# A change to a kernel

A Trainium2 kernel in raw Bass. Each change is traced through the code before it is run; then its result is given, and at the end why.

## The inputs

From the reference program:

~~~python
D_MODEL = 1024
BATCH = 1
SEQ = 256
DEPTH = 2
N_A_LAYERS = DEPTH // 2
N_B_LAYERS = DEPTH - N_A_LAYERS
POOL_WINDOWS = (2, 4, 8, 16)
N_POOL_GROUPS = len(POOL_WINDOWS)
POOL_GROUP = D_MODEL // N_POOL_GROUPS
HEAD_DIM = 64
N_HEADS = D_MODEL // HEAD_DIM
MOBA_BLOCK = 256
MOBA_TOPK = 3
Q_BLOCK = 128
NUM_BUCKETS = 32
MAX_DISTANCE = 128
D_FF = -(-8 * D_MODEL // (3 * 256)) * 256
EPS = 1e-6
DEPTH_2 = 1
CTX_LEN = 256
GRID_W = 64
HG_HEADS = 4
HG_DK = 128
HG_DV = 128
HG_KEY_WIDTH = HG_HEADS * HG_DK
HG_WIDTH = HG_HEADS * HG_DV
HG_CHUNK = 16
CM_CHUNK = 128
CM_GROUPS = 4
CM_WIDTH = 512
CM_GROUP_DIM = CM_WIDTH // CM_GROUPS
ROWS_PER_CHUNK = CM_CHUNK // GRID_W
SPLIT_IDX = (HG_KEY_WIDTH, 2 * HG_KEY_WIDTH, 3 * HG_KEY_WIDTH, 3 * HG_KEY_WIDTH + HG_WIDTH,
             3 * HG_KEY_WIDTH + 2 * HG_WIDTH, 3 * HG_KEY_WIDTH + 2 * HG_WIDTH + 2 * CM_WIDTH)
D_IN = 3 * HG_KEY_WIDTH + 2 * HG_WIDTH + 2 * CM_WIDTH + 2 * D_MODEL
N_EXPERTS = 64
TOP_K = 8
def setup_inputs(seed=0):
    out = dict(first_inputs(seed))
    for name, value in second_inputs(seed + 1).items():
        if name != "x":
            out[name + "_2"] = value
    return out
def setup_inputs(seed=0):
    import zlib
    import numpy as np
    out = dict(_drawn_inputs(seed))
    spreads = {}
    factors = {'ctx_2': 4.952,
     'c_ctx_2': 5.013,
     'g_post_ffn_2': 4.032,
     'lb_logits_2': 6.733,
     'g_hgrn_out_2': 2.775,
     'cm_ln_b_2': 5.651}
    for name, (base, spread) in spreads.items():
        noise = np.random.default_rng([zlib.crc32(name.encode()), seed]).standard_normal(out[name].shape)
        drawn = base * np.exp(spread * noise) if base else spread * noise
        out[name] = jnp.asarray(drawn.astype(out[name].dtype))
    for name, factor in factors.items():
        out[name] = (out[name] * factor).astype(out[name].dtype)
    return out
~~~

## The kernel

This version passes the check below. Parts that the changes do not touch are left out, as marked.

~~~python
import math
from contextlib import ExitStack, contextmanager
import numpy as np
import concourse.bass as bass
from concourse import mybir
P = 128
T = 256
NT = T // P
D = 1024
KD = D // P
D_FF = 2816
HID = 256
FFN_UNITS = D_FF // HID
# ... lines 14 to 16 left out
ROW = D + EXPERTS
EXPERT_ROW = KD * 2 * HID + 2 * D
# ... lines 19 to 23 left out
SPAN = T + P
WINDOWS = (2, 4, 8, 16)
# ... lines 26 to 38 stand in the diff
for _q in range(10, 16):
    STEPS += [(True, _q), (False, 16 + _q)]
MAIN_AT = [STEPS.index((False, _p)) for _p in range(EXPERTS // 2)]
TABLE_AT = [_p + (EXPERTS // 2 if _spill else 0) for _spill, _p in STEPS]
SPILL_AT = [STEPS.index((True, _q)) for _q in range(SPILL // 2)]
FEAT = {}
_at = 0
for _name, _n in (("norm_mixer0", 8), ("norm_mixer1", 8), ("norm_ffn0", 8), ("norm_ffn1", 8), ("kv_norm", 8),
                  ("g_pre_mix", 8), ("g_pre_ffn", 8), ("g_hgrn", 1), ("b_ada", 48), ("b_spatial", 4), ("c", 16)):
# ... lines 48 to 52 left out
for _name, _n in (("pool_scale", 1024), ("final_norm", 1024), ("gt1_b", 1024), ("gt2_b", 1024), ("g_post_mix", 1024),
                  ("g_post_ffn", 1024), ("ln_g", 512), ("ln_b", 512), ("lb", 2048), ("b_router", 64)):
    ROWS[_name] = (_at, _at + _n)
    _at += _n
NROWS = _at
# ... lines 58 to 64 stand in the diff
SLOT = {}
_at = 0
for _name, _n in (("down", 256), ("row", 128), ("expert", 48)):
# ... lines 68 to 70 left out
def constants():
    u, t = np.arange(P)[:, None], np.arange(P)[None, :]
    c = np.zeros((P, NCONST), np.float32)
    def put(name, value):
        a, b = CONST[name]
        c[:value.shape[0], a:b] = value
    put("ident", (u == t).astype(np.float32))
    put("flip", (u == P - 1 - t).astype(np.float32))
    put("prefix", (u <= t).astype(np.float32))
    put("after", (u > t).astype(np.float32))
    put("before", (u < t).astype(np.float32))
    put("ones", np.ones((P, P), np.float32))
    mid = t // CHUNK * CHUNK + CHUNK // 2 - 1
    inner = ((u > mid) & (u <= t)).astype(np.float32) - ((u > t) & (u <= mid)).astype(np.float32)
    levels = [inner]
    for half in (CHUNK, 2 * CHUNK, 4 * CHUNK):
        m = t // (2 * half) * 2 * half + half
        levels.append(np.where(t < m, (u > t) & (u < m), (u >= m) & (u <= t)).astype(np.float32))
    put("levels", np.concatenate(levels, axis=1))
# ... lines 90 to 97 stand in the diff
        cnt = np.minimum(q + 1, w)
        pools.append(((s <= q) & (s > q - w)) / cnt.astype(np.float32) - (s == q))
    pool = np.stack(pools, 1).astype(np.float32)
    pool = np.concatenate([pool[:P].reshape(P, 4 * T), pool[P:, :, P:].reshape(P, 4 * P)], axis=1)
    causal = np.repeat((u <= t).astype(np.int32)[:, None, :], GLA_HEADS, axis=1).reshape(P, GLA_HEADS * P)
    n = T - 1 - np.arange(SPAN)
    exact = BUCKETS // 2
    far = np.maximum(n, exact).astype(np.float32)
# ... lines 106 to 112 stand in the diff
    def __call__(self, name, extra=0):
        v = self.n.get(name, 0) + extra
        return v if self.i is None else v + self.i * self.per.get(name, 0)
    def add(self, name, k=1):
        self.n[name] = self.n.get(name, 0) + k
    @contextmanager
    def loop(self, eng, times, per):
# ... lines 120 to 123 left out
            self.i = None
        for name, v in self.n.items():
# ... lines 126 to 132 stand in the diff
    AXX = mybir.AxisListType.X
    es = ExitStack()
    with es:
# ... lines 136 to 138 left out
        def place(start, *wanted):
            made = []
            for name, shape, *dt in wanted:
                n = 4 * int(np.prod(shape[1:]))
                assert start + n <= size, (name, start, n)
                made.append(nc.alloc_sbuf_tensor_at(name, shape, dt[0] if dt else f32, offset=slab_at + start))
                start += (n + 31) // 32 * 32
            return (*made, start)
# ... lines 147 to 157 stand in the diff
        pool_m, pool_s, oneh, rb, rv, _ = place(
            unit_end, ("pool_m", [P, 4 * T + 4 * P]), ("pool_s", [P, D]), ("oneh", [BUCKETS, SPAN]),
            ("rb", [BUCKETS, HEADS]), ("rv", [HEADS, SPAN]))
        q_even, q_odd, kT, v_tok, pt0, pt1, pr_odd, mx, rs, rr, att_end = place(
# ... lines 162 to 169 stand in the diff
        tail = (size - 4 * (2 * 512 + 2 * D) - 64) // 32 * 32
        s0, gt1, gt2, _ = place(
            tail, ("s0", [P, 2, 512]), ("gt1", [P, D]), ("gt2", [P, D]))
# ... lines 173 to 180 left out
        zf_c, _ = place(o_dir_at, ("zf_c", [P, 2, NT, 512]))
        zv_c, _ = place(ki_at, ("zv_c", [P, NT, 512]))
        lbr, gate_rows, ctx_tok, end = place(
            unit_end + 4 * D, ("lbr", [P, 2, 2, 512]), ("gate_rows", [P, 4, D]), ("ctx_tok", [P, NT, D]))
        assert end <= tail
        sgl, u_tok, end = place(phase, ("sgl", [P, NT, 512]), ("u_tok", [P, NT, CM]))
        assert end <= lbend
        vl, ga0, _ = place(xn_at, ("vl", [P, NT, CM]), ("ga0", [P, NT, 512]))
        sq, ga1, gb0, gb1, g_hi, g_lo, end = place(
# ... lines 190 to 192 left out
        squares, _ = place(lbend, ("squares", [P, D]))
        ln_g, ln_b, wst, st8, st8b, mean, end = place(
# ... lines 195 to 203 left out
        own_hi, end = place(tail + 4 * 1024 - two_weights, ("own_hi", [P, 6, 2 * PIECE]))
        own_lo, _ = place(0, ("own_lo", [P, 6, 2 * PIECE]))
        spill_w, end = place(2 * 4 * EXPERT_ROW, ("spill_w", [P, 2, EXPERT_ROW]))
        assert end <= 49152 * 2
        h_tok, end = place(routed, ("h_tok", [P, NT, ROW]))
        rows_in, _ = place(routed, ("rows_in", [P, 2, ROW]))
        slot_l, slot_at, weight_at, owner, w_slot, spilled, e_any, tmp32, counts, rest, wprod, slt, end = place(
# ... lines 211 to 214 left out
        squares_f, _ = place(routed, ("squares_f", [P, D]))
        y_hi, y_lo, _ = place(phase, ("y_hi", [P, D], f32r), ("y_lo", [P, D], f32r))
        gate_s, a_s, aT, to_tok, end = place(
            unit_end, ("gate_s", [P, HID]), ("a_s", [P, HID]), ("aT", [P, 2, P]), ("to_tok", [P, 2, T], f32r))
        assert end <= unit_end + 6144
        xT, tokens, keys, end = place(
            xn_at, ("xT", [P, KD, P]), ("tokens", [EXPERTS, T]), ("keys", [EXPERTS, 2, T]))
        assert end <= xn_at + 8192
        ps = es.enter_context(nc.psum_tensor("ps", [P, 8, 512], f32))
        scratch = nc.dram_tensor("bias_scratch", (HEADS, P, SPAN), f32, kind="Internal").ap()
        h_rows = nc.dram_tensor("h_rows", (T + 1, ROW), f32, kind="Internal").ap()
        def const(name, rows_=P):
            a, b = CONST[name]
            return cst[0:rows_, a:b]
# ... lines 229 to 234 left out
        ident = const("ident")
        def whole(k):
# ... lines 237 to 244 left out
        def sem(name):
            assert name not in names
            names.add(name)
            return es.enter_context(nc.semaphore(name))
        loaded = [sem(f"loaded{i}") for i in range(RAW // 2)]
        hi_ready, lo_ready, piece_used = sem("hi_ready"), sem("lo_ready"), sem("piece_used")
        g_free = sem("g_free")
        x_ready, rms_ready, xn_ready = sem("x_ready"), sem("rms_ready"), sem("xn_ready")
        t_done, h_hi, h_lo = sem("t_done"), sem("h_hi"), sem("h_lo")
        silu_ready, act_ready, act_t, act_hi = sem("silu_ready"), sem("act_ready"), sem("act_t"), sem("act_hi")
        dve_step, act_step, pool_step = sem("dve_step"), sem("act_step"), sem("pool_step")
        in_x, in_first, in_second, in_fin, in_gate, in_ctx, in_merge, in_router = (
            sem(f"in_{n}") for n in ("x", "first", "second", "fin", "gate", "ctx", "merge", "router"))
        zero_ready = sem("zero_ready")
        bias_mm, bias_rows, bias_out, bias_in = (sem(f"bias_{n}") for n in ("mm", "rows", "out", "in"))
# ... lines 260 to 267 stand in the diff
            sem(n) for n in ("sig_ready", "f_ready", "log_ready", "k_ready"))
        flip_mm, flip_ready = sem("flip_mm"), sem("flip_ready")
        ctx_sums, ctx_decays, ctx_keys_ready, ctx_state_mm, ctx_state_ready = (
            sem(f"ctx_{n}") for n in ("sums", "decays", "keys_ready", "state_mm", "state_ready"))
        (decay_sums, scan_transposed, decays_ready, decayed_ready, scan_weights_mm, scan_weights_ready, ats_zero,
         rest_sums, rest_decays, rest_keys_ready, state_mm, scan_out_mm, scan_tile_done, back_mm, scan_sum_ready) = (
            sem(n) for n in ("decay_sums", "scan_transposed", "decays_ready", "decayed_ready", "scan_weights_mm",
                             "scan_weights_ready", "ats_zero", "rest_sums", "rest_decays", "rest_keys_ready",
                             "state_mm", "scan_out_mm", "scan_tile_done", "back_mm", "scan_sum_ready"))
        side_free = sem("side_free")
        silu_g, gelu_r, gate_r = sem("silu_g"), sem("gelu_r"), sem("gate_r")
        (merge_squares, merge_rms, branch_a_ready, branch_a_t, branch_a_hi, branch_a_lo, layer_norm_ready, spatial_mm,
         branch_b_ready, branch_b_t, branch_b_hi, branch_b_lo) = (
            sem(n) for n in ("merge_squares", "merge_rms", "branch_a_ready", "branch_a_t", "branch_a_hi",
                             "branch_a_lo", "layer_norm_ready", "spatial_mm", "branch_b_ready", "branch_b_t",
                             "branch_b_hi", "branch_b_lo"))
        router_split, router_mm, logits_ready, scores_ready = (
            sem(n) for n in ("router_split", "router_mm", "logits_ready", "scores_ready"))
        sums_done = sem("sums_done")
        rstd_ready = sem("rstd_ready")
        y_squared = sem("y_squared")
        h_full = sem("h_full")
# ... lines 290 to 296 stand in the diff
        own_in = [sem(f"own_in{i}") for i in range(12)]
        rows_got = [sem(f"rows_got{i}") for i in range(2)]
        spill_in = [sem(f"spill_in{i}") for i in range(2)]
        rows_t, rows_t_act, rows_t_dve, w_slot_ready = (
            sem(n) for n in ("rows_t", "rows_t_act", "rows_t_dve", "w_slot_ready"))
        gu_half, gu_done, gate_ready_m, a_ready, a_turned, aT_ready, y_done, y_hi_ready, y_lo_ready, to_tok_ready = (
            sem(n) for n in ("gu_half", "gu_done", "gate_ready_m", "a_ready", "a_turned", "aT_ready", "y_done",
                             "y_hi_ready", "y_lo_ready", "to_tok_ready"))
# ... lines 305 to 312 stand in the diff
        def expert_gu(s, half, k):
# ... lines 314 to 322 left out
        UNITS_PER = {"piece": 12, "pe": 12, "fill": 2, "act": 4, "t": 2}
        def kc(d, t):
            return ex[:, 2 * d + t, :, :].rearrange("p h n -> p (h n)")
# ... lines 326 to 357 stand in the diff
                    sp.dma_start(tile[:, l, :], moe[e * P:(e + 1) * P, (l // 2) * 2 * PIECE:(l // 2 + 1) * 2 * PIECE]
# ... lines 359 to 368 stand in the diff
                sp.wait_ge(res_ready, t + 1)
                sp.dma_start(out[t * P:(t + 1) * P, :], x_tok[:, t, :]).then_inc(stored, 16)
            sp.wait_ge(stored, 16 * NT)
        @block.gpsimd
        def _(pool):
# ... lines 374 to 377 left out
            def shifted_lo():
                for k in range(KD):
                    pool.wait_ge(h_full, pos("full", k + 1))
                    nc.gpsimd.tensor_tensor(x_lo[:, k, :], whole(k), x_hi[:, k, :].bitcast(f32), ALU.subtract
                                            ).then_inc(h_lo, 1)
                pos.add("full", KD)
            nc.gpsimd.memset(eps[:, :], EPS).then_inc(zero_ready, 1)
            nc.gpsimd.memset(zero[:, :].bitcast(f32), 0.0).then_inc(zero_ready, 1)
            pool.wait_ge(in_first, 48)
            row(pool_s[:, :], "pool_scale").then_inc(in_second, 16)
# ... lines 388 to 393 stand in the diff
            shifted = bass.AP(tensor=scratch.tensor, offset=scratch.offset + P - 1,
# ... lines 395 to 401 left out
            pool.dma_start(ctx_tok[:, :, :], ctx.rearrange("(t p) d -> p t d", p=P)).then_inc(in_ctx, 16)
# ... lines 403 to 409 left out
            nc.gpsimd.tensor_tensor(lbr[:, :, 0, :], lbr[:, :, 0, :], lbr[:, :, 1, :], ALU.subtract).then_inc(lb_diff, 1)
            pool.wait_ge(gate_ready, 1)
            for g, dst in enumerate((gt1, gt2)):
                nc.gpsimd.tensor_tensor(dst[:, :], dst[:, :], gate_rows[:, g, :], ALU.add).then_inc(pool_step, 1)
                pool.wait_ge(pool_step, g + 1)
                nc.gpsimd.tensor_tensor(dst[:, :], dst[:, :], gate_rows[:, 2 + g, :], ALU.mult).then_inc(gates_done, 1)
# ... lines 416 to 420 left out
            pool.dma_start(wr[:, :, :].rearrange("p k e -> p (k e)"), w_router).then_inc(in_router, 16)
            row(br[:, :], "b_router").then_inc(in_router, 16)
            pool.dma_start(slt[:, :], slots_c).then_inc(in_router, 16)
            pool.dma_start(h_rows[T:T + 1, :].rearrange("o (a b) -> (o a) b", a=17), zero[0:17, 0:64].bitcast(f32)
# ... lines 425 to 432 stand in the diff
                for b in range(2):
# ... lines 434 to 454 left out
        def _(pe):
# ... lines 456 to 468 left out
            def piece():
                pe.wait_ge(lo_ready, pos("piece", 1))
                return pos.n.get("piece", 0) % RING
            def done(last):
                last.then_inc(piece_used, 1)
                pos.add("piece")
# ... lines 475 to 481 left out
            def chunk(hi, lo, kts=tuple(range(KD)), banks=None, waits=True):
# ... lines 483 to 487 left out
                for j in range(len(kts) // 2):
                    slot = piece()
# ... lines 490 to 498 left out
            def chunk_t(hi, lo):
# ... lines 500 to 502 left out
                for j in range(KD // 2):
                    slot = piece()
# ... lines 505 to 531 left out
            def gu(j):
# ... lines 533 to 535 left out
                slot = piece()
# ... lines 537 to 553 left out
            def last_down():
                slots = []
# ... lines 556 to 567 left out
            def down(fills):
                for j in range(2):
                    slot = piece()
# ... lines 571 to 612 left out
            for j in range(2):
                slot = piece()
                for g in range(2):
                    grp = 2 * j + g
                    for kk in range(2):
                        wait_h(2 * grp + kk)
                        for t in range(NT):
                            c = slice(g * 512 + kk * 256, g * 512 + (kk + 1) * 256)
                            last = three(ps[:, 2 * t + j, g * 256:(g + 1) * 256], x_hi[tok(2 * grp + kk, t)],
                                         x_lo[tok(2 * grp + kk, t)], w_hi[:, slot, c], w_lo[:, slot, c],
                                         kk == 0, kk == 1)
# ... lines 624 to 630 stand in the diff
            units(2, 3)
            pos.add("h", 8)
# ... lines 633 to 643 stand in the diff
            def scores(b):
# ... lines 645 to 667 left out
            def attend(b):
# ... lines 669 to 672 left out
                for i in range(4):
# ... lines 674 to 677 left out
                              start=True, stop=False)
# ... lines 679 to 714 stand in the diff
            for c in range(2):
                chunk(x_hi, x_lo, banks=(4 + c, 6 + c), waits=False)
            norm_t(version=XR_WO)
            pe.wait_ge(gate_ready, 1)
# ... lines 719 to 969 left out
        def _(act):
            pos = Pos()
            def step(ins):
                ins.then_inc(act_step, 1)
                pos.add("step")
                act.wait_ge(act_step, pos("step"))
# ... lines 976 to 991 stand in the diff
            def load_sqrt():
                step(nc.scalar.activation(warm[:, :], eps[:, :], ACT.Sqrt))
            def root(parts, version=None):
# ... lines 995 to 999 left out
                nc.scalar.activation(rms[:, :], ss[:, :], ACT.Sqrt, scale=1.0 / D, bias=eps[:, :]).then_inc(
# ... lines 1001 to 1094 left out
            nc.scalar.activation(csil[:, :, :].rearrange("p k c -> p (k c)"), vec("c"), ACT.Silu).then_inc(c_silu, 1)
# ... lines 1096 to 1100 left out
            norm_hi(x_hi, vec("norm_mixer1"), None, again=True)
            def after_chunks(k):
                for _ in range(k):
                    pos.add("pe", 4)
                    ahead()
            after_chunks(6)
            def exps(b):
                p0, p1 = probs(b)
                act.wait_ge(p_raw, 2 * b + 2)
                for n, pr in enumerate((p0, p1)):
                    for i in range(4):
                        c = 4 * n + i
                        nc.scalar.activation(pr[:, i, :], pr[:, i, :], ACT.Exp, bias=mx[:, b % 2, c:c + 1],
# ... lines 1114 to 1133 stand in the diff
            units(0, 4)
            act.wait_ge(in_ctx, 16)
# ... lines 1136 to 1139 left out
            act.wait_ge(h_lo, pos("h"))
# ... lines 1141 to 1199 left out
            ga_, _ = FEAT["g_hgrn"]
# ... lines 1201 to 1250 left out
        def _(dve):
            pos = Pos()
            def step(ins):
                ins.then_inc(dve_step, 1)
                pos.add("step")
                dve.wait_ge(dve_step, pos("step"))
            def prep(k):
# ... lines 1258 to 1264 stand in the diff
                prep(min(pos.n.get("pe", 0) + RING, N_PIECES) - hold - pos.n.get("piece", 0))
            def inverse():
                dve.wait_ge(rms_ready, pos("rms", 1))
                pos.add("rms")
                step(nc.vector.reciprocal(rstd[:, :], rms[:, :]))
            def inverse_shared():
                dve.wait_ge(rms_ready, pos("rms", 1))
                pos.add("rms")
                nc.vector.reciprocal(rstd[:, :], rms[:, :]).then_inc(rstd_ready, 1)
                pos.add("rstd")
                dve.wait_ge(rstd_ready, pos("rstd"))
# ... lines 1276 to 1354 left out
            def copy_fill(dst, transposed=False):
                b = pos.n["fill"] % 2
                pos.add("fill")
                dve.wait_ge(piece_used, pos("pe"))
# ... lines 1359 to 1364 left out
            ahead()
            dve.wait_ge(in_first, 48)
# ... lines 1367 to 1373 stand in the diff
                                             pool_s[:, :], ALU.mult))
                nc.vector.tensor_tensor(x_tok[:, t, :], x_tok[:, t, :], xn[:, t, :], ALU.add).then_inc(x_ready, 1)
            dve.wait_ge(bias_mm, 1)
            step(nc.vector.tensor_copy(rv[:, :], ps[0:HEADS, 4, 0:SPAN]))
            nc.vector.memset(rv[:, T:SPAN], -BIG).then_inc(bias_rows, 1)
# ... lines 1379 to 1387 stand in the diff
            ahead(2)
            norm_lo([(h2_hi, h2_lo, vec("kv_norm"), None)])
# ... lines 1390 to 1392 left out
            for dst, transposed in ((kT[:, 0:4, :], True), (kT[:, 4:8, :], True), (v_tok[:, :, 0:512], False),
                                    (v_tok[:, :, 512:], False)):
                pos.add("pe", 4)
                ahead(1)
                copy_fill(dst, transposed=transposed)
                ahead()
            for c in range(2):
                pos.add("pe", 4)
                ahead(1)
                copy_queries(c)
                ahead()
            def raw_scores(b):
                p0, p1 = probs(b)
                base = 3 * (b % 2)
                dve.wait_ge(s_done, b + 1)
                if b >= 2:
                    dve.wait_ge(pt_done, b - 1)
                for n, (pr, src, rel) in enumerate((
                        (p0, ps[:, base, :].rearrange("p (h k) -> p h k", h=4), bias[:, 4 * b:4 * b + 4, P:T]),
                        (p1, ps[:, base + 1:base + 3, :].rearrange("p a (h k) -> p (a h) k", h=2),
# ... lines 1413 to 1424 stand in the diff
                dve.wait_ge(p_exp, 8 * (b + 1))
                step(nc.vector.reciprocal(rr[:, :], rs[:, b % 2, :]))
# ... lines 1427 to 1433 stand in the diff
                nc.vector.tensor_copy(pt1[:, :, :], ps[:, 3 * (b % 2), :].rearrange("p (h q) -> p h q", h=4)
# ... lines 1435 to 1454 stand in the diff
                    step(ins)
                else:
                    ins.then_inc(mod_ready, 1)
            pos.add("pe", 4)
            ahead()
            dve.wait_ge(gate_mm, 1)
            step(nc.vector.tensor_copy(gt1[:, :], ps[:, 0:2, :].rearrange("p a b -> p (a b)")))
            nc.vector.tensor_copy(gt2[:, :], ps[:, 2:4, :].rearrange("p a b -> p (a b)")).then_inc(gate_ready, 1)
# ... lines 1463 to 1600 left out
            gh, _ = FEAT["g_hgrn"]
# ... lines 1602 to 1607 left out
            bs, _ = FEAT["b_spatial"]
# ... lines 1609 to 1622 left out
            for c in range(2):
                cols = slice(c * 512, (c + 1) * 512)
# ... lines 1625 to 1730 left out
            def take_rows(s):
                dve.wait_ge(rows_t, 2 * s + 2)
                nc.vector.tensor_copy(xT[:, 4:8, :].rearrange("p k c -> p (k c)"), ps[:, 3, :]).then_inc(rows_t_dve, 1)
                a, _ = SLOT["expert"]
# ... lines 1735 to 1753 left out
            def spill_tables():
# ... lines 1755 to 1760 left out
                r, _ = SLOT["row"]
# ... lines 1762 to 1795 left out
def kernel(**inputs):
    import concourse.bacc as _bacc
    from concourse.bass_utils import run_bass_kernel_spmd as _run
    nc, arrays, _ = assemble(_bacc, inputs)
    r = _run(nc, [arrays], core_ids=[0])
    return r.results[0]["out_dram"].reshape(1, T, D)
def stream_of(a):
    pieces = []
    def cols(w, c0, width=512):
        k = w.shape[0] // P
        part = w[:, c0:c0 + width].reshape(k // 2, 2, P, width)
        pieces.extend(part.transpose(0, 2, 1, 3).reshape(k // 2, P, 2 * width))
# ... lines 1808 to 1818 left out
    def ffn(layer):
        gu, down = a["w_gate_up"][layer], a["w_down"][layer]
        units([(gu, u * HID, D_FF + u * HID) for u in range(FFN_UNITS)], [(down, u * HID) for u in range(FFN_UNITS)])
# ... lines 1822 to 1833 stand in the diff
    w_in = a["w_in_2"][0]
# ... lines 1835 to 1848 left out
def experts_of(a):
    gu = a["w_expert_gu_2"][0].reshape(EXPERTS, KD, P, 2 * HID).transpose(0, 2, 1, 3).reshape(EXPERTS * P, KD * 2 * HID)
# ... lines 1851 to 1857 stand in the diff
        feat[:, lo:hi] = v.reshape(hi - lo, P).T
# ... lines 1859 to 1871 left out
    rows = np.zeros((1, NROWS), np.float32)
    for name, v in (("pool_scale", a["pool_scale"]), ("final_norm", a["final_norm"]),
# ... lines 1874 to 1876 left out
        lo, hi = ROWS[name]
# ... lines 1878 to 1884 stand in the diff
def assemble(bacc, inputs):
# ... lines 1886 to 1894 left out
~~~

## The check

Each version is built for the chip and then run in the instruction-level simulator with its race detector on. The run must end, and the outputs must be finite and agree with the reference within bounds. A version can fail by a data race, a semaphore race, a deadlock, NaN or inf, wrong values, a read of memory that it has not written, or a refusal by the build. The simulator fills memory that was never written with NaN and refuses most reads of bytes that still belong to an earlier tile. The race detector takes semaphore waits and drains, with what follows from them, as order. Queue order serves between TensorE's matmuls and transposes, except in the row-tile case below; on another engine it does not order a compute instruction's write after an earlier compute instruction's read, whatever the distance. It also counts as data races, when nothing orders them, two engines on one PSUM bank and 32-partition quadrant, reads included; two matmuls from different row tiles of one tiling mode into one bank and quadrant; and two Pool instructions in which different Q7 cores both read or both write the same 16 partitions, the cores being counted from each operand's start partition. A wait on an engine's compute instruction covers its earlier compute instructions. Most reads of SBUF or PSUM bytes last written under another tensor's name are refused, padding included.

## Change 1, to the kernel above

~~~diff
--- before.py
+++ after.py
@@ -26,13 +26,22 @@
 GLA_HEADS = 4
 CHUNK = 16
 CM = 512
-ADA_CHUNKS = 12
+ADA_GROUPS = ((0, 1, 2, 3), (6, 7, 8, 9), (4, 5, 10, 11))
+ADA_LOADS = KD * len(ADA_GROUPS)
 EPS = 1e-6
 BIG = 1e30
 ROUTED_SCALE = 2.5
 PIECE = 1024
 RAW = 12
 RING = 4
+BEFORE_KV = 1 + 3 * FFN_UNITS
+ADA_AT = [BEFORE_KV + 6 + 4 * _n + _i for _n in range(4) for _i in range(2)]
+ADA_AT += [ADA_AT[-1] + 1 + _i for _i in range(ADA_LOADS - len(ADA_AT))]
+def raw_piece(n):
+    load = n // 2
+    for at in ADA_AT:
+        load += at <= load
+    return 2 * load + n % 2
 STEPS = [(False, _p) for _p in range(6)]
 for _q in range(10):
     STEPS += [(True, _q), (False, 6 + 2 * _q), (False, 7 + 2 * _q)]
@@ -58,7 +67,7 @@
 CONST = {}
 _at = 0
 for _name, _n in (("ident", 128), ("flip", 128), ("prefix", 128), ("after", 128), ("before", 128), ("ones", 128),
-                  ("levels", 512), ("sel_lat", 128)):
+                  ("levels", 512)):
     CONST[_name] = (_at, _at + _n)
     _at += _n
 NCONST = _at
@@ -90,8 +99,7 @@
     pair = np.arange(EXPERTS // 2)[None, :]
     slots = np.concatenate([np.repeat(T - np.arange(T)[None, :], P, axis=0), np.repeat(u + 1, P, axis=1),
                             T - (2 * pair + (u >= SLOTS)), np.zeros((P, SPILL // 2))], axis=1).astype(np.float32)
-    r = np.arange(4)[:, None]
-    put("sel_lat", np.repeat((r % 2 == 0).astype(np.float32), P, axis=1))
+    select = np.repeat((u == 32 * np.arange(4)[None, :]).astype(np.float32), P, axis=1)
     s, q = np.arange(T)[:, None], np.arange(T)[None, :]
     pools = []
     for w in WINDOWS:
@@ -106,7 +114,7 @@
     large = exact + (np.log(far / exact) / math.log(MAX_DISTANCE / exact) * (BUCKETS - exact)).astype(np.int32)
     bucket = np.where(n < exact, n, np.minimum(large, BUCKETS - 1))
     buckets = ((np.arange(BUCKETS)[:, None] == bucket[None, :]) & (n >= 0)[None, :]).astype(np.float32)
-    return c, pool, causal, buckets, slots
+    return c, pool, causal, buckets, slots, select
 class Pos:
     def __init__(self):
         self.n, self.i, self.per = {}, None, {}
@@ -126,7 +134,7 @@
             d = v - start.get(name, 0)
             assert d == per.get(name, 0), (name, d)
             self.n[name] = v + d * (times - 1)
-def program(nc, stream, moe, x, ctx, feat, rows, consts, pool_c, slots_c, causal_c, buckets_c, rel_bias, w_router,
+def program(nc, stream, moe, x, ctx, feat, rows, consts, pool_c, slots_c, select_c, causal_c, buckets_c, rel_bias, w_router,
             w_spatial, out):
     f32, f32r, i32 = mybir.dt.float32, mybir.dt.float32r, mybir.dt.int32
     ALU, ACT = mybir.AluOpType, mybir.ActivationFunctionType
@@ -147,11 +155,10 @@
         raw, w_hi, w_lo, x_hi, x_lo, x_tok, xn_at = place(
             0, ("raw", [P, RAW, PIECE]), ("w_hi", [P, RING, PIECE], f32r), ("w_lo", [P, RING, PIECE], f32r),
             ("x_hi", [P, KD, T], f32r), ("x_lo", [P, KD, T], f32r), ("x_tok", [P, NT, D]))
-        (xn, cst, causal, ft, eps, zero, ss, rms, rstd, mod, gains, csil, ad, warm, phase) = place(
+        (xn, cst, causal, ft, eps, zero, ss, rms, rstd, mod, gains, csil, warm, phase) = place(
             xn_at, ("xn", [P, NT, D]), ("cst", [P, NCONST]), ("causal", [P, GLA_HEADS, P], i32), ("ft", [P, NFEAT]), ("eps", [P, 1]),
             ("zero", [P, P], f32r), ("ss", [P, 2]), ("rms", [P, 2]), ("rstd", [P, 2]), ("mod", [P, 48, 2]),
-            ("gains", [P, 3, KD]), ("csil", [P, KD, 2]), ("ad", [P, KD, 4], f32r),
-            ("warm", [P, 1]))
+            ("gains", [P, 3, KD]), ("csil", [P, KD, 2]), ("warm", [P, 1]))
         a_hi, a_lo, a_tok, sg, unit_end = place(
             phase, ("a_hi", [P, NT, HID], f32r), ("a_lo", [P, NT, HID], f32r), ("a_tok", [P, NT, HID]),
             ("sg", [P, NT, HID]))
@@ -162,8 +169,8 @@
             phase, ("q_even", [P, KD, T]), ("q_odd", [P, KD, T]), ("kT", [P, KD, T]), ("v_tok", [P, NT, D]),
             ("pt0", [P, 4, T]), ("pt1", [P, 4, P]), ("pr_odd", [P, 12 * P]), ("mx", [P, 2, 8]), ("rs", [P, 2, 8]),
             ("rr", [P, 8]))
-        h2_hi, h2_lo, _ = place(att_end, ("h2_hi", [P, KD, T], f32r), ("h2_lo", [P, KD, T], f32r))
-        ada_out, end = place(att_end, ("ada_out", [4, 6 * D]))
+        h2_hi, h2_lo, h2_end = place(att_end, ("h2_hi", [P, KD, T], f32r), ("h2_lo", [P, KD, T], f32r))
+        ad, select, ada_out, end = place(h2_end, ("ad", [P, KD, 32]), ("select", [P, 4, P]), ("ada_out", [P, 3, 512]))
         bias, _ = place(size - 4 * HEADS * T, ("bias", [P, HEADS, T]))
         assert end <= size - 4 * HEADS * T
         fin_g, _ = place(unit_end, ("fin_g", [P, D]))
@@ -260,8 +267,8 @@
         q_zero, s_done, p_raw, p_exp, p_ready, pt_done, pt0_ready, pt1_ready, pv_done, o_hi, o_lo = (
             sem(n) for n in ("q_zero", "s_done", "p_raw", "p_exp", "p_ready", "pt_done", "pt0_ready", "pt1_ready",
                              "pv_done", "o_hi", "o_lo"))
-        c_silu, ad_ready, ada_copied, mod_mm, mod_ready, gate_mm, gate_ready, gates_done = (
-            sem(n) for n in ("c_silu", "ad_ready", "ada_copied", "mod_mm", "mod_ready", "gate_mm", "gate_ready",
+        c_silu, ad_ready, ada_used, ada_copied, mod_mm, mod_ready, gate_mm, gate_ready, gates_done = (
+            sem(n) for n in ("c_silu", "ad_ready", "ada_used", "ada_copied", "mod_mm", "mod_ready", "gate_mm", "gate_ready",
                              "gates_done"))
         lb_diff, lb_ready = sem("lb_diff"), sem("lb_ready")
         sig_ready, f_ready, log_ready, k_ready = (
@@ -290,7 +297,7 @@
         res_ready, stored = sem("res_ready"), sem("stored")
         h_back, h_tok_ready, mask_ready, mask_t, comb_ready = (
             sem(n) for n in ("h_back", "h_tok_ready", "mask_ready", "mask_t", "comb_ready"))
-        rows_zero, rows_h, rows_comb = sem("rows_zero"), sem("rows_h"), sem("rows_comb")
+        rows_zero, rows_in_dram = sem("rows_zero"), sem("rows_in_dram")
         tokens_ready, slots_mm, slots_ready = sem("tokens_ready"), sem("slots_mm"), sem("slots_ready")
         counts_ready, base_mm, spilled_ready, spill_mm, spill_ready = (
             sem(n) for n in ("counts_ready", "base_mm", "spilled_ready", "spill_mm", "spill_ready"))
@@ -305,8 +312,7 @@
         moe_sum = sem("moe_sum")
         XR_POOL, XR_FFN0, XR_WO, XR_FFN1, XR_FIN, XR_MIX = 2, 4, 6, 8, 10, 12
         LOADS = stream.shape[0]
-        N_PIECES = 2 * LOADS
-        MOD_TILES = (*range(16), *range(24, 40))
+        N_PIECES = 2 * (LOADS - ADA_LOADS)
         Z0 = 2 * FFN_UNITS + 6
         BRANCHED = N_PIECES - 6 - 8
         S = len(STEPS)
@@ -326,32 +332,28 @@
         block = es.enter_context(nc.Block())
         @block.sync
         def _(sp):
-            def load(l, slot, free_at):
-                if free_at is not None:
-                    sp.wait_ge(lo_ready, free_at)
+            def load(l):
+                slot, before = l % (RAW // 2), l - RAW // 2
+                if before in ADA_AT:
+                    sp.wait_ge(ada_used, ADA_AT.index(before) + 1)
+                elif before >= 0:
+                    sp.wait_ge(lo_ready, 2 * (before + 1 - sum(at < before for at in ADA_AT)))
                 sp.dma_start(raw[:, 2 * slot:2 * slot + 2, :].rearrange("p a b -> p (a b)"),
                              stream[l]).then_inc(loaded[slot], 16)
             sp.dma_start(x_tok[:, :, :], x.rearrange("(t p) d -> p t d", p=P)).then_inc(in_x, 16)
             sp.dma_start(cst[:, :], consts).then_inc(in_first, 16)
             sp.dma_start(ft[:, :], feat).then_inc(in_first, 16)
             sp.dma_start(pool_m[:, :], pool_c).then_inc(in_first, 16)
-            half = RAW // 2
             sp.wait_ge(in_x, 16)
-            for l in range(2 * half):
-                load(l, l % half, None if l < half else 2 * (l - half) + 2)
-            whole = (LOADS - 2 * half) // half
-            with sp.Fori(0, whole) as i:
-                for j in range(half):
-                    load(i * half + (2 * half + j), j, i * RAW + (RAW + 2 * j + 2))
-            for l in range((2 + whole) * half, LOADS):
-                load(l, l % half, 2 * (l - half) + 2)
+            for l in range(LOADS):
+                load(l)
             def own(p):
                 for l in range(6):
                     tile, slot = (own_hi, own_lo)[p % 2], 6 * (p % 2) + l
                     if p == 0 and l == 0:
                         sp.wait_ge(piece_used, BRANCHED)
                     elif p == 1:
-                        sp.wait_ge(lo_ready, 2 * (LOADS - 1 - (LOADS - 1 - l) % 6) + 2)
+                        sp.wait_ge(lo_ready, N_PIECES - 2 * ((LOADS - 1 - l) % 6))
                     elif p >= 2 and l % 2 == 0:
                         sp.wait_ge((gu_half, gu_done, y_done)[l // 2], MAIN_AT[p - 2] + 1)
                     e = 2 * p + l % 2
@@ -359,10 +361,10 @@
                                  ).then_inc(own_in[slot], 16)
             own(0)
             sp.wait_ge(h_tok_ready, 2)
-            sp.dma_start(h_rows[0:T, 0:D].rearrange("(t p) d -> p t d", p=P), h_tok[:, :, 0:D]).then_inc(rows_h, 16)
+            sp.dma_start(h_rows[0:T, 0:D].rearrange("(t p) d -> p t d", p=P), h_tok[:, :, 0:D]).then_inc(rows_in_dram, 16)
             sp.wait_ge(comb_ready, 1)
             sp.dma_start(h_rows[0:T, D:ROW].rearrange("(t p) d -> p t d", p=P), h_tok[:, :, D:ROW]
-                         ).then_inc(rows_comb, 16)
+                         ).then_inc(rows_in_dram, 16)
             for p in range(1, EXPERTS // 2):
                 own(p)
             for t in range(NT):
@@ -388,6 +390,8 @@
             pool.dma_start(oneh[:, :], buckets_c).then_inc(in_second, 16)
             pool.dma_start(rb[:, :], rel_bias).then_inc(in_second, 16)
             pool.dma_start(causal[:, :, :].rearrange("p h k -> p (h k)"), causal_c).then_inc(in_second, 16)
+            pool.dma_start(select[:, :, :].rearrange("p j c -> p (j c)"), select_c).then_inc(in_second, 16)
+            nc.gpsimd.memset(ad[:, :, :], 0.0).then_inc(zero_ready, 1)
             pool.wait_ge(bias_rows, 1)
             pool.dma_start(scratch, rv[:, :].unsqueeze(1).to_broadcast([HEADS, P, SPAN])).then_inc(bias_out, 16)
             pool.wait_ge(bias_out, 16)
@@ -425,8 +429,7 @@
                            ).then_inc(rows_zero, 16)
             shifted_lo()
             pool.wait_ge(rows_zero, 16)
-            pool.wait_ge(rows_h, 16)
-            pool.wait_ge(rows_comb, 16)
+            pool.wait_ge(rows_in_dram, 32)
             def fetch_weights(q):
                 pool.wait_ge(spill_ready, 1)
                 pool.wait_ge(gu_done if q == 0 else y_done, 1 if q == 0 else SPILL_AT[q - 1] + 1)
@@ -624,7 +627,7 @@
                 done(last)
             pos.add("h", 8)
             pos.n["fill"] = 0
-            pe.wait_ge(in_second, 64)
+            pe.wait_ge(in_second, 80)
             pe.matmul(ps[0:HEADS, 4, 0:SPAN], rb[:, :], oneh[:, :], start=True, stop=True).then_inc(bias_mm, 1)
             pe.wait_ge(bias_rows, 1)
             norm_t(version=XR_POOL)
@@ -633,11 +636,31 @@
             norm_t()
             for _ in range(2):
                 chunk_t(h2_hi, h2_lo)
+            def modulation(loads):
+                for _ in range(loads):
+                    n = pos.n.get("ada", 0)
+                    pos.add("ada")
+                    g, k = n // KD, n % KD
+                    l = ADA_AT[n]
+                    slot = l % (RAW // 2)
+                    if k == 0 and g:
+                        pe.wait_ge(ada_copied, g)
+                    pe.wait_ge(loaded[slot], 16 * (l // (RAW // 2) + 1))
+                    for j in range(4):
+                        last = pe.matmul(ps[32 * j:32 * (j + 1), 7, :], ad[:, k, :],
+                                         raw[:, 2 * slot + j // 2, (j % 2) * 512:(j % 2 + 1) * 512], start=k == 0,
+                                         stop=k == KD - 1)
+                    last.then_inc(ada_used, 1)
+            pe.wait_ge(ad_ready, 1)
             for _ in range(2):
                 chunk(h2_hi, h2_lo)
+                if pos.n.get("ada", 0) == 0:
+                    pe.wait_ge(h_lo, pos("h", 16))
+                modulation(2)
             pos.add("h", 8)
             for _ in range(2):
                 chunk_t(x_hi, x_lo)
+                modulation(2)
             pos.add("h", 8)
             pe.wait_ge(g_free, pos("fill"))
             pe.wait_ge(q_zero, 2)
@@ -679,36 +702,23 @@
                     last = pe.matmul(ps[rows_, 6, c + P:c + T], v_tok[:, 1, h * DH:(h + 1) * DH],
                                      pt1[:, i, :], start=False, stop=True)
                 last.then_inc(pv_done, 1)
-            def modulation(c):
-                if c:
-                    pe.wait_ge(ada_copied, c)
-                for k in range(KD):
-                    if k % 2 == 0:
-                        slot = piece()
-                    cols = slice((k % 2) * 512, (k % 2 + 1) * 512)
-                    pe.matmul(ps[0:4, 7, :], ad[:, k, :], w_hi[:, slot, cols], start=k == 0, stop=False)
-                    last = pe.matmul(ps[0:4, 7, :], ad[:, k, :], w_lo[:, slot, cols], start=False, stop=k == KD - 1)
-                    if k % 2:
-                        done(last)
             scores(0)
             scores(1)
-            pe.wait_ge(ad_ready, 1)
             for b in range(4):
-                modulation(3 * b)
+                modulation(2)
                 transpose_probs(b)
-                modulation(3 * b + 1)
+                modulation(1)
                 attend(b)
-                modulation(3 * b + 2)
+                modulation(1)
                 if b < 2:
                     scores(b + 2)
-            pe.wait_ge(ada_copied, ADA_CHUNKS)
-            for m in MOD_TILES:
-                last = pe.transpose(ps[:, 7, 4 * m:4 * m + 4], ada_out[:, m * P:(m + 1) * P], ident[0:4, 0:4])
+            pe.wait_ge(ada_copied, 3)
+            for g, bank in ((0, 7), (1, 5)):
+                for o in range(4):
+                    last = pe.transpose(ps[:, bank, o * P:(o + 1) * P], ada_out[:, g, o * P:(o + 1) * P], ident)
             last.then_inc(mod_mm, 1)
-            for g, first in enumerate((2 * D, 5 * D)):
-                for c in range(2):
-                    last = pe.matmul(ps[:, 2 * g + c, :], const("sel_lat", 4),
-                                     ada_out[:, first + c * 512:first + (c + 1) * 512], start=True, stop=True)
+            for j in range(4):
+                last = pe.matmul(ps[:, j, :], select[:, j, :], ada_out[:, 2, :], start=True, stop=True)
             last.then_inc(gate_mm, 1)
             pe.wait_ge(mod_ready, 1)
             pe.wait_ge(o_lo, 4)
@@ -976,16 +986,17 @@
             def prep(k):
                 for _ in range(k):
                     n = pos.n.get("piece", 0)
+                    r = raw_piece(n)
                     if n % 2 == 0:
-                        at = n // 2 % (RAW // 2)
-                        times = n // RAW
+                        at = r // 2 % (RAW // 2)
+                        times = r // RAW
                         full = 16 * (times + 1)
                         if pos.i is not None:
                             full = full + pos.i * 16
                         act.wait_ge(loaded[at], full)
                     if pos.i is not None or n >= RING:
                         act.wait_ge(piece_used, pos("piece", 1 - RING))
-                    nc.scalar.activation(w_hi[:, n % RING, :], raw[:, n % RAW, :], ACT.Copy).then_inc(hi_ready, 1)
+                    nc.scalar.activation(w_hi[:, n % RING, :], raw[:, r % RAW, :], ACT.Copy).then_inc(hi_ready, 1)
                     pos.add("piece")
             def ahead(hold=0):
                 prep(min(pos.n.get("pe", 0) + RING, N_PIECES) - hold - pos.n.get("piece", 0))
@@ -1114,20 +1125,17 @@
                                              accum_out=rs[:, b % 2, c:c + 1]).then_inc(p_exp, 1)
             exps(0)
             for b in range(4):
-                after_chunks(1)
                 act.wait_ge(pt_done, b + 1)
                 if b:
                     act.wait_ge(pv_done, b)
                 base = 3 * (b % 2)
                 nc.scalar.activation(pt0[:, :, :], ps[:, base + 1:base + 3, :].rearrange("p a (h q) -> p (a h) q", h=2),
                                      ACT.Copy).then_inc(pt0_ready, 1)
-                after_chunks(1)
                 if b < 3:
                     exps(b + 1)
                 act.wait_ge(pv_done, b + 1)
                 nc.scalar.activation(x_hi[:, 2 * b:2 * b + 2, :],
                                      ps[:, 6, :].rearrange("p (k t) -> p k t", k=2), ACT.Copy).then_inc(o_hi, 1)
-                after_chunks(1)
             after_chunks(2)
             norm_hi(x_hi, vec("norm_ffn1"), None)
             root([x_tok[:, t, :] for t in range(NT)], XR_WO)
@@ -1258,7 +1266,7 @@
                 for _ in range(k):
                     n = pos.n.get("piece", 0)
                     dve.wait_ge(hi_ready, pos("piece", 1))
-                    nc.vector.tensor_tensor(w_lo[:, n % RING, :], raw[:, n % RAW, :],
+                    nc.vector.tensor_tensor(w_lo[:, n % RING, :], raw[:, raw_piece(n) % RAW, :],
                                             w_hi[:, n % RING, :].bitcast(f32), ALU.subtract).then_inc(lo_ready, 1)
                     pos.add("piece")
             def ahead(hold=0):
@@ -1367,7 +1375,7 @@
             norm_lo([(x_hi, x_lo, vec("norm_mixer0"), None)])
             pos.add("pe", 2)
             ahead()
-            dve.wait_ge(in_second, 64)
+            dve.wait_ge(in_second, 80)
             dve.wait_ge(piece_used, pos("pe"))
             for t in range(NT):
                 step(nc.vector.tensor_tensor(xn[:, t, :], ps[:, 2 * t:2 * t + 2, :].rearrange("p a b -> p (a b)"),
@@ -1379,9 +1387,8 @@
             norm_lo([(x_hi, x_lo, vec("norm_ffn0"), None)])
             inverse_shared()
             dve.wait_ge(c_silu, 1)
-            step(nc.vector.tensor_copy(ad[:, :, 0:2], csil[:, :, :]))
-            nc.vector.tensor_tensor(ad[:, :, 2:4], csil[:, :, :], ad[:, :, 0:2].bitcast(f32),
-                                    ALU.subtract).then_inc(ad_ready, 1)
+            dve.wait_ge(zero_ready, 3)
+            nc.vector.tensor_copy(ad[:, :, 0:2], csil[:, :, :]).then_inc(ad_ready, 1)
             units(2, 3)
             add_residual(1)
             norm_x(x_tok)
@@ -1413,12 +1420,10 @@
                          bias[:, 4 * b:4 * b + 4, :]))):
                     step(nc.vector.scalar_tensor_tensor(pr, src, DH ** -0.5, rel, ALU.mult, ALU.add))
                     nc.vector.reduce_max(mx[:, b % 2, 4 * n:4 * n + 4], pr, AXX, negate=True).then_inc(p_raw, 1)
-            def copy_modulation(c):
-                pos.add("pe", 4)
-                ahead(1)
-                dve.wait_ge(piece_used, pos("pe"))
-                nc.vector.tensor_copy(ada_out[:, c * 512:(c + 1) * 512], ps[0:4, 7, :]).then_inc(ada_copied, 1)
-                ahead()
+            def copy_modulation(g):
+                dve.wait_ge(ada_used, (g + 1) * KD)
+                nc.vector.tensor_copy(ada_out[:, g, :], ps[:, 7, :]).then_inc(ada_copied, 1)
+            copy_modulation(0)
             raw_scores(0)
             for b in range(4):
                 p0, p1 = probs(b)
@@ -1427,7 +1432,6 @@
                 step(nc.vector.tensor_tensor(p0, p0, rr[:, 0:4].unsqueeze(2).to_broadcast([P, 4, P]), ALU.mult))
                 nc.vector.tensor_tensor(p1, p1, rr[:, 4:8].unsqueeze(2).to_broadcast([P, 4, T]),
                                         ALU.mult).then_inc(p_ready, 1)
-                copy_modulation(3 * b)
                 dve.wait_ge(pt_done, b + 1)
                 if b:
                     dve.wait_ge(pv_done, b)
@@ -1435,20 +1439,21 @@
                                       ).then_inc(pt1_ready, 1)
                 if b < 3:
                     raw_scores(b + 1)
-                copy_modulation(3 * b + 1)
                 dve.wait_ge(o_hi, b + 1)
                 nc.vector.tensor_tensor(x_lo[:, 2 * b:2 * b + 2, :],
                                         ps[:, 6, :].rearrange("p (k t) -> p k t", k=2),
                                         x_hi[:, 2 * b:2 * b + 2, :].bitcast(f32), ALU.subtract).then_inc(o_lo, 1)
-                copy_modulation(3 * b + 2)
+                if b % 2:
+                    copy_modulation((b + 1) // 2)
             dve.wait_ge(mod_mm, 1)
             a, b_ = FEAT["b_ada"]
-            for m in (slice(0, 16), slice(24, 40)):
-                parts = ps[:, 7, 4 * m.start:4 * m.stop].rearrange("p (m c) -> p m c", c=4)
-                shape = [P, m.stop - m.start, 2]
-                step(nc.vector.tensor_tensor(mod[:, m, :], parts[:, :, 0:2],
-                                             ft[:, a + m.start:a + m.stop].unsqueeze(2).to_broadcast(shape), ALU.add))
-                step(nc.vector.tensor_tensor(mod[:, m, :], mod[:, m, :], parts[:, :, 2:4], ALU.add))
+            for bank, m in ((7, 0), (5, 24)):
+                parts = ps[:, bank, :].rearrange("p (o j r) -> p j o r", o=4, j=4)
+                for j in range(4):
+                    at = m + 4 * j
+                    step(nc.vector.tensor_tensor(
+                        mod[:, at:at + 4, :], parts[:, j, :, 0:2],
+                        ft[:, a + at:a + at + 4].unsqueeze(2).to_broadcast([P, 4, 2]), ALU.add))
             for n, (g, m, c) in enumerate((("g_pre_mix", 8, 0), ("g_pre_mix", 8, 1), ("g_pre_ffn", 32, 0))):
                 ins = nc.vector.scalar_tensor_tensor(gains[:, n, :], mod[:, m:m + 8, c], 1.0, vec(g), ALU.add, ALU.mult)
                 if n < 2:
@@ -1822,12 +1827,18 @@
     pw = a["pool_w"][0].reshape(2, 2, 2, P, 256)
     pieces.extend(pw.transpose(0, 3, 1, 2, 4).reshape(2, P, 1024))
     ffn(0)
+    w_ada = a["w_ada_2"][0].reshape(KD, P, 12, 512)
+    modulation = [w_ada[k][:, list(g)].reshape(P, 2, PIECE).transpose(1, 0, 2) for g in ADA_GROUPS for k in range(KD)]
+    def ada(n):
+        for _ in range(n):
+            pieces.extend(modulation.pop(0))
     for c in range(4):
         cols(a["w_kv"], c * 512)
+        ada(2 * (c >= 2))
     for c in range(2):
         cols(a["w_q"][0], c * 512)
-    for c in range(ADA_CHUNKS):
-        cols(a["w_ada_2"][0], c * 512)
+        ada(2)
+    ada(len(modulation))
     for c in range(2):
         cols(a["w_o"][0], c * 512)
     ffn(1)
@@ -1851,7 +1862,7 @@
     down = a["w_expert_down_2"][0].reshape(EXPERTS, 2, P, D).transpose(0, 2, 1, 3).reshape(EXPERTS * P, 2 * D)
     return np.concatenate([gu, down], axis=1)
 def layouts(a):
-    consts, pool, causal, buckets, slots = constants()
+    consts, pool, causal, buckets, slots, select = constants()
     feat = np.zeros((P, NFEAT), np.float32)
     def vec(name, v):
         lo, hi = FEAT[name]
@@ -1878,7 +1889,7 @@
         rows[0, lo:hi] = v.reshape(-1)
     return {
         "stream": stream_of(a), "moe": experts_of(a), "x": a["x"][0], "ctx": a["ctx_2"][0], "feat": feat, "rows": rows, "consts": consts,
-        "pool_c": pool, "slots_c": slots, "causal_c": causal, "buckets_c": buckets, "rel_bias": a["rel_bias"],
+        "pool_c": pool, "slots_c": slots, "select_c": select, "causal_c": causal, "buckets_c": buckets, "rel_bias": a["rel_bias"],
         "w_router": a["w_router_2"][0].reshape(KD, P, EXPERTS).transpose(1, 0, 2).reshape(P, KD * EXPERTS),
         "w_spatial": a["w_spatial_2"][0].transpose(2, 0, 1).reshape(P, GLA_HEADS * P),
     }
~~~

### Trace

1. Hunks in order.
   - Constants: `ADA_GROUPS`, `ADA_LOADS` = 24, `ADA_AT`, `raw_piece`; `sel_lat` goes and `select` comes.
   - Placement: `ad` becomes f32 [P,8,32]; `ad`, `select` and `ada_out` [P,3,512] follow `h2_lo`.
   - Semaphores: `ada_used` is new; `rows_h` and `rows_comb` merge into `rows_in_dram`.
   - `N_PIECES` drops the ada loads, and `MOD_TILES` goes.
   - SP: the loads are unrolled, waiting on `ada_used` or `lo_ready`.
   - Pool: a select DMA on `in_second` (80), a memset of `ad`, and a wait for 32 on the rows.
   - PE: `modulation(loads)` reads `raw` directly into bank 7, four quadrants; the transposes go to banks 7 and 5; the gates use `select`.
   - ACT and DVE: raw index through `raw_piece`; `after_chunks(1)` and the per-chunk copies are removed; `copy_modulation(g)` runs three times.
   - Host: the stream is reordered.

2. Load numbering. One pool load plus 11 units of 3 loads gives `BEFORE_KV` = 34. Each 512-column chunk is 4 pieces, or 2 loads. The chunks kv0 to kv2 take 34..39, ada 40,41; kv3 42,43, ada 44,45; q0 46,47, ada 48,49; q1 50,51, ada 52,53; then 16 ada loads 54..69; `w_o` begins at 70. `ADA_AT` gives 40,41,44,45,48,49,52,53,54..69, which is 24 entries. The host's `ada(2 * (c >= 2))`, `ada(2)` and `ada(len(modulation))` give the same order.

3. `raw_piece`. Piece 80 has load 40; 40 and 41 are skipped, giving load 42, which is kv3. Piece 92 has load 46; the entries 40,41,44,45,48,49,52,53 lift it to 54, and 54..69 lift it to 70. So pieces 92..95 lie in loads 70 and 71, the first `w_o` chunk.

4. Space. With `sel_lat` and the old `ad` gone, `xn_at` = 106496 and the block up to `warm` is 17088 bytes, so `phase` = 123584. The attention buffers are 45216, so `att_end` = 168800; `h2` adds 16384, giving 185184; 1024 + 2048 + 6144 gives 194400. With 16384 for `bias` the need is 210784, against 210400 before. The usable partition is about 208 KiB; the line that sets `size` is left out. The printed numbers show about 2,000 bytes to spare against that figure, so no refusal is shown.

5. Operands of the new matmul. `ad[:, k, :]` and `raw[...]` are both f32; the output is 32 partitions at 32j in bank 7. The Trainium skill's PSUM page says a first matmul clears the bits per bank and 32-partition quadrant, so the four `start=k == 0` groups do not erase each other. All use the same 128 rows, hence no row-tile conflict.

6. Who writes `ad`, `select` and `ada_out` before they are read? The memset raises `zero_ready` to 3, and DVE has `dve.wait_ge(zero_ready, 3)` before the copy, which raises `ad_ready`; PE waits for that. PE waits `in_second` for 80, covering the select DMA. `ada_out` is written whole on 128 partitions by the three copies, and PE has `pe.wait_ge(ada_copied, 3)`. Columns 2..31 of `ad` are zero, so no NaN enters.

7. Values. In the transpose, column o*128 + 32j + r holds chunk j, sub-tile o, row r. `parts[:, j, :, 0:2]` goes to `mod[:, at:at + 4, :]` with at = m + 4j: groups (0..3) and (6..9) give tiles 0..15 and 24..39. The `select` row 32j picks column 0, as `sel_lat` did with its hi and lo rows. The last group (4,5,10,11) gives 2D and 5D. The values agree.

8. Bank reuse. Bank 5 last held the b = 3 scores and transposes. ACT reads it for `pt0`, then raises `o_hi`, which DVE waits for before its last `ada_copied`; PE's wait for 3 covers that. The default banks of `chunk` are left out. `pe.wait_ge(h_lo, pos("h", 16))` precedes the first use of bank 7.

9. `rows_in_dram`: two DMAs on one semaphore, and the only printed wait is for 32, the full sum. The DMA page's caution about shared semaphores concerns smaller totals; 32 needs both complete.

10. Do the SP waits form a cycle? For l = 46, before = 40, so `ada_used` 1. For l = 60, before = 54, index 8, so `ada_used` 9. For l = 70, before = 64, index 8 + 10 = 18, so `sp.wait_ge(ada_used, ADA_AT.index(before) + 1)` asks for 19. SP issues loads in order, so load 70 also stands behind load 60.

11. When is load 70 first wanted? DVE's two query trips end with `pos.add("pe", 4)`, `ahead(1)`, `copy_queries(c)`, `ahead()`. At the end of q1, `pe` = 68 + 6*4 = 92; it is the same count on which the fill copies wait through `dve.wait_ge(piece_used, pos("pe"))`. The last `ahead()` calls `prep(min(92 + 4, N_PIECES) - piece)`, so DVE must form `w_lo` for pieces up to 95, and each waits on `hi_ready`. ACT's `after_chunks(6)` likewise ends with `ahead()` at 92, and there `act.wait_ge(loaded[at], full)` for piece 92 names load 70 (slot 4). Both stand before attention: ACT has not reached `exps(0)`, and DVE has not reached `copy_modulation(0)`.

12. Can PE raise `ada_used` to 19 without them? The first 8 ada loads are consumed in the chunk phase, so `ada_used` reaches 8. PE then does `scores(0)`, `scores(1)` and enters `modulation(2)` with n = 8: g = 1, k = 0, hence `pe.wait_ge(ada_copied, 1)`. That increment comes only from `copy_modulation(0)` on DVE, behind the `ahead()` of step 11. DVE waits for `hi_ready` from ACT; ACT waits for load 70; SP stands at load 60 wanting `ada_used` 9; PE waits for DVE.

13. Could a smaller lead escape it? Reaching piece 92 needs only `pe` of 89 or more, and after q1 it is 92. The ring condition, `piece_used` 89 for piece 92, is already met, so it does not change the order. In the old stream pieces 92..95 were the first modulation chunk, whose loads waited only on `lo_ready`; the lead was harmless there. Even if DVE made its first copy, n = 18 belongs to group 2, which needs `ada_copied` 2, after b = 1 of an attention that ACT cannot start.

14. Remaining: the removed `after_chunks(1)` waits ordered ACT's `x_hi` writes after PE's query chunks; `act.wait_ge(pt_done, b + 1)` now stands there and covers earlier PE work. The opening lines of `attend` are left out, so its wait for bank 6 is not judged.

15. Forecast: the circle SP → PE → DVE → ACT → SP is fixed by counts and arises on every schedule, before any output. The other places close or rest on unseen lines. The run should stop with all four queues waiting.

Verdict before the run: it deadlocks (chance of passing: 4 in 100).

### Result

The version deadlocked.

~~~text
DeadlockException: Deadlock detected!
simulate(): machine quiescent with 17 timeline(s) still parked — deadlock:
  core 0 I-2603: parked on SemWait { wait: SyncWait { sync_type: semaphore, id: 109, ant_name: Some("g_free"), wait_mode: sem_ge_imm, wait_value: Some(17), wait_reg: None }, receive_overhead_ns: 12 }
  core 0 I-296: parked on SemWait { wait: SyncWait { sync_type: semaphore, id: 149, ant_name: Some("ada_used"), wait_mode: sem_ge_imm, wait_value: Some(9), wait_reg: None }, receive_overhead_ns: 0 }
  core 0 I-784: parked on SemWait { wait: SyncWait { sync_type: semaphore, id: 110, ant_name: Some("x_ready"), wait_mode: sem_ge_imm, wait_value: Some(6), wait_reg: None }, receive_overhead_ns: 8 }
  core 0 I-8162: parked on SemWait { wait: SyncWait { sync_type: semaphore, id: 104, ant_name: Some("loaded4"), wait_mode: sem_ge_imm, wait_value: Some(192), wait_reg: None }, receive_overhead_ns: 4 }
  core 0 I-9565: parked on SemWait { wait: SyncWait { sync_type: semaphore, id: 106, ant_name: Some("hi_ready"), wait_mode: sem_ge_imm, wait_value: Some(93), wait_reg: None }, receive_overhead_ns: 7 }
[cut]
~~~

## Trying a fix

Steps 10 to 12 found this circle: `ada_used` 9 is SP at load 60, `loaded4` 192 is load 70, and `hi_ready` 93 is piece 92. `g_free` 17 shows the stop one trip earlier, before `copy_queries(1)`. Piece 92 must wait until attention ends.

~~~diff
--- before.py
+++ after.py
@@ -1115,5 +1115,6 @@
                     pos.add("pe", 4)
                     ahead()
-            after_chunks(6)
+            after_chunks(5)
+            pos.add("pe", 4)
             def exps(b):
                 p0, p1 = probs(b)
@@ -1406,7 +1407,9 @@
             for c in range(2):
                 pos.add("pe", 4)
-                ahead(1)
+                if c == 0:
+                    ahead(1)
                 copy_queries(c)
-                ahead()
+                if c == 0:
+                    ahead()
             def raw_scores(b):
                 p0, p1 = probs(b)
~~~

Both engines stop at 92 prepared pieces while `pe` still reaches 92, so attention can consume the ada loads that SP needs consumed before load 70. The later `after_chunks(2)` and `ahead()` at 96 catch up; piece 99 needs only `piece_used` 96, as before. `lo_ready` 92 suffices for load 57. The risk is a race in attention that the deadlock hid, since the old per-chunk waits are gone and `attend` is partly unseen. Chance of passing: 76 in 100.

The patched version passed the check.

The pass confirms that the circle is gone; nothing was run on a chip. The patch cures the fault and gives up preparing pieces 92 to 95 during attention. "one trip earlier" is false: the stop is in the same q1 trip, at its first `ahead(1)`, and its `g_free` reading rests on left-out lines. "must wait until attention ends" is too strong: `ada_used` 19 comes at b = 2. Neither hunk was tested alone.

## Why change 1 failed

A wait ends only if its increment does not depend on work that stands after the wait, on the waiting engine or on engines that need that work. The counts in the code decide this case: ACT and DVE ask ahead for load 70, and SP can issue it only after PE has consumed ada loads that PE reaches only after later work of ACT and DVE. Before the change the loads waited only on `lo_ready`, in piece order, so a lead of four pieces was harmless. A chip would hang too: the Trainium skill's page on hangs names unsatisfiable semaphore waits as a cause.

The trace in hindsight. The forecast was right, and steps 10 and 11 decided it: load 70 behind load 60, wanted on ACT and DVE before attention.

Step 12 is false in "PE then does `scores(0)`, `scores(1)` and enters `modulation(2)`". DVE blocks already in `ahead(1)`, before `copy_queries(1)`, since pieces up to 91 were made at a count of 88 and this call starts 92. Step 11 errs at the same place: it takes the last `ahead()` for the call on DVE that first wants load 70. PE therefore likely stands at its wait on `g_free`, ahead of `scores(0)`, and not at `ada_copied` 1. SP, ACT and DVE are held in the same circle either way.

Steps 4 and 14 rested partly on left-out lines. The patched version keeps the placement, so the space doubt is settled, and its run raised no objection about bank 6.

To carry over. When a consumer stops using a load stream in order and later loads wait on a new semaphore, find the first prefetch that reaches past the rerouted loads. Check that the new semaphore can rise far enough for that load, and for the loads queued before it, without work that stands after the prefetch.
